# A change to a kernel

A Trainium2 kernel in raw Bass for eight cores. Each change is traced through the code before it is run; then its result is given, and at the end why.

## The inputs

From the reference program:

~~~python
D_MODEL = 1024
BATCH = 8
SEQ = 2048
DEPTH = 2
CHUNK = 64
Q_BLOCK = 128
N_A = DEPTH // 2
N_B = DEPTH - N_A
CONV_W = 3
N_HEADS = 8
QK_NOPE = 128
QK_ROPE = 64
V_HEAD = 128
Q_LORA = 384
KV_LORA = 256
D_FF = 2816
ROPE_THETA = 10000.0
EPS = 1e-6
NEG_INF = -1e30
MAX_POS_OFFSET = 8192
kernel_name = 'yoco_shortconv_mla_convffn'
def setup_inputs(seed: int = 0) -> dict:
    key = jax.random.key(seed)
    ks = jax.random.split(key, 32)
    f32 = jnp.float32
    resid = (2 * DEPTH) ** -0.5
    def w(k, shape, fan_in, extra=1.0):
        return jax.random.normal(k, shape, f32) * (fan_in ** -0.5) * extra
    def gain(k, shape):
        return 1.0 + 0.02 * jax.random.normal(k, shape, f32)
    x = jax.random.normal(ks[0], (BATCH, SEQ, D_MODEL), f32)
    offsets = jax.random.randint(ks[1], (BATCH, 1), 0, MAX_POS_OFFSET, dtype=jnp.int32)
    positions = offsets + jnp.arange(SEQ, dtype=jnp.int32)[None, :]
    return {
        'x': x,
        'positions': positions,
        'attn_norm': gain(ks[2], (DEPTH, D_MODEL)),
        'ffn_norm': gain(ks[3], (DEPTH, D_MODEL)),
        'final_norm': gain(ks[4], (D_MODEL,)),
        'sc_w_in': w(ks[5], (N_A, D_MODEL, 3 * D_MODEL), D_MODEL),
        'sc_conv_w': w(ks[6], (N_A, CONV_W, D_MODEL), CONV_W),
        'sc_w_out': w(ks[7], (N_A, D_MODEL, D_MODEL), D_MODEL, resid),
        'kv_in_norm': gain(ks[8], (D_MODEL,)),
        'w_dkv': w(ks[9], (D_MODEL, KV_LORA), D_MODEL),
        'kv_latent_norm': gain(ks[10], (KV_LORA,)),
        'w_kr': w(ks[11], (D_MODEL, QK_ROPE), D_MODEL),
        'w_uk': w(ks[12], (KV_LORA, N_HEADS * QK_NOPE), KV_LORA),
        'w_uv': w(ks[13], (KV_LORA, N_HEADS * V_HEAD), KV_LORA),
        'w_dq': w(ks[14], (N_B, D_MODEL, Q_LORA), D_MODEL),
        'q_latent_norm': gain(ks[15], (N_B, Q_LORA)),
        'w_uq': w(ks[16], (N_B, Q_LORA, N_HEADS * (QK_NOPE + QK_ROPE)), Q_LORA),
        'w_o': w(ks[17], (N_B, N_HEADS * V_HEAD, D_MODEL), N_HEADS * V_HEAD, resid),
        'ffn_w_up': w(ks[18], (DEPTH, D_MODEL, 2 * D_FF), D_MODEL),
        'ffn_conv_w': w(ks[19], (DEPTH, CONV_W, D_FF), CONV_W),
        'ffn_conv_b': 0.02 * jax.random.normal(ks[20], (DEPTH, D_FF), f32),
        'ffn_w_down': w(ks[21], (DEPTH, D_FF, D_MODEL), D_FF, resid),
    }
~~~

## The kernel

This version passes the check below. Parts that the changes do not touch are left out, as marked.

~~~python
import contextlib
import math
import numpy as np
import concourse.bass as bass
import concourse.mybir as mybir
from concourse.bass_utils import run_bass_kernel_spmd
F32 = mybir.dt.float32
BF16 = mybir.dt.bfloat16
I32 = mybir.dt.int32
ALU = mybir.AluOpType
AF = mybir.ActivationFunctionType
S = 2048
D = 1024
NTT = 4
TT = 512
DFF = 2816
NHC = 22
GRP = 4
NHEAD = 8
EPS = 1e-6
SCALE = 192.0 ** -0.5
TWO_PI = 2.0 * math.pi
C_ATTN = 0
C_FFN = 16
C_FINAL = 32
C_KVIN = 40
C_KVLAT = 48
C_QLAT = 50
C_SCW = 56
C_FCW = 80
C_FCB = 212
C_INVF = 256
C_SIGN = 257
C_BIAS = 258
C_NCOL = 264
SAME_ENG_SYNC = True
class Res:
    __slots__ = ("name", "last_w", "readers")
    def __init__(self, name):
        self.name = name
        self.last_w = None
        self.readers = []
class Op:
    __slots__ = ("eng", "fn", "deps", "dma", "signal", "seq", "waits", "idx")
class Prog:
    ENGS = ("pe", "act", "dve", "pool", "sp")
    def __init__(self):
        self.ops = []
    def add(self, eng, fn, r=(), w=(), dma=None):
        op = Op()
        op.eng = eng
        op.fn = fn
        op.dma = dma
        op.idx = len(self.ops)
        op.signal = False
        op.seq = None
        deps = {}
        for res in r:
            if res.last_w is not None:
                deps[res.last_w] = True
        for res in w:
            if res.last_w is not None:
                deps[res.last_w] = True
            for rd in res.readers:
                deps.setdefault(rd, False)
        deps.pop(op.idx, None)
        op.deps = deps
        for res in r:
            res.readers.append(op.idx)
        for res in w:
            res.last_w = op.idx
            res.readers = []
        self.ops.append(op)
        return op
    def emit(self, nc, block, stack):
# ... lines 76 to 107 left out
        esem = {e: stack.enter_context(nc.semaphore("s_" + e)) for e in self.ENGS}
        dsem = {k: stack.enter_context(nc.semaphore("d_%s" % (k,))) for k in dma_cnt}
        waited = {e: {} for e in self.ENGS}
        per_eng = {e: [] for e in self.ENGS}
        for op, lst in zip(ops, need):
# ... lines 113 to 118 left out
            for key, val in ws.items():
                if waited[op.eng].get(key, 0) >= val:
                    continue
                waited[op.eng][key] = val
                out.append((dsem[key[1]] if key[0] == "d" else esem[key[1]], val))
            op.waits = out
            per_eng[op.eng].append(op)
        def run(eng_name):
            def body(e):
                for op in per_eng[eng_name]:
                    for sem, val in op.waits:
                        e.wait_ge(sem, val)
                    if op.fn is None:
                        continue
                    ins = op.fn(e)
                    if op.dma is not None:
                        ins.then_inc(dsem[op.dma], 16)
                    elif op.signal:
                        ins.then_inc(esem[eng_name], 1)
            return body
        block.tensor(run("pe"))
# ... lines 140 to 144 left out
class Buf:
    BLK = 512
    def __init__(self, nc, stack, name, nbytes):
        self.nbytes = nbytes
        self.h = stack.enter_context(nc.sbuf_tensor("sb_" + name, [128, nbytes // 2], BF16))
        self.b16 = self.h[:, :]
        self.f32 = self.h[:, :].bitcast(F32)
        self.i32 = self.h[:, :].bitcast(I32)
        self.blocks = [Res("%s_%d" % (name, i)) for i in range((nbytes + self.BLK - 1) // self.BLK)]
    def at(self, off, n, dt=BF16, p=(0, 128)):
        sz = 2 if dt == BF16 else 4
        assert off % sz == 0 and off + n * sz <= self.nbytes
        base = self.b16 if dt == BF16 else (self.f32 if dt == F32 else self.i32)
        ap = base[p[0]:p[1], off // sz: off // sz + n]
        return View(ap, self.blocks[off // self.BLK: (off + n * sz + self.BLK - 1) // self.BLK])
class View:
    __slots__ = ("ap", "res")
    def __init__(self, ap, res):
        self.ap = ap
        self.res = res
def flat(items):
    out = []
    for it in items:
        if isinstance(it, (list, tuple)):
            out.extend(flat(it))
        elif isinstance(it, View):
            out.extend(it.res)
        else:
            out.append(it)
    return out
class BankPool:
    def __init__(self, ids):
        self.ids = list(ids)
        self.i = 0
    def next(self):
        b = self.ids[self.i % len(self.ids)]
        self.i += 1
        return b
    def resize(self, n):
        b = self.ids[(self.i - 1) % len(self.ids)] if self.i else -1
        self.ids = list(range(n))
        self.i = (b + 1) % n if b < n else 0
def build(stop_after=None):
    nc = bass.Bass("TRN2", target_bir_lowering=False)
    prog = Prog()
    def add(eng, fn, r=(), w=(), dma=None):
        return prog.add(eng, fn, r=flat(r), w=flat(w), dma=dma)
    def dram(name, shape, dt, kind="ExternalInput"):
        return nc.dram_tensor(name, shape, dt, kind=kind).ap()
    xT_d = dram("xT", [NTT, 128, 8 * TT], F32)
    pos_d = dram("pos", [128, S], I32)
    cst_d = dram("cst", [128, C_NCOL], F32)
    cb_d = dram("cb", [128, 256], F32)
    win_d = dram("w_in", [8, 128, 8 * 3 * 128], F32)
    wout_d = dram("w_out", [8, 128, 8 * 128], F32)
# ... lines 200 to 207 left out
    wo_d = dram("w_o", [8, 128, 8 * 128], F32)
    out_d = dram("outT", [NTT, 128, 8 * TT], F32, kind="ExternalOutput")
    with contextlib.ExitStack() as stack:
        def buf(name, nbytes):
            return Buf(nc, stack, name, nbytes)
        K = 1024
        h = buf("h", 64 * K)
        A = buf("A", 32 * K)
        B = buf("B", 32 * K)
        W1 = buf("W1", 4 * K)
        W2 = buf("W2", 12 * K)
        W3 = buf("W3", 12 * K)
        W4 = buf("W4", 16 * K)
        Dg = buf("Dg", 512 + 8 * K)
        E = buf("E", 19 * K)
        cstb = buf("cst", 4 * C_NCOL)
        cbb = buf("cb", 512)
        sq = buf("sq", 4 * K)
        rsb = buf("rs", 2 * K)
        hal = buf("hal", 64)
        banks = [stack.enter_context(nc.psum_tensor("ps%d" % i, [128, TT], F32)) for i in range(8)]
        PS = [Res("PS%d" % i) for i in range(8)]
        HAL = [Res("HAL%d" % j) for j in range(8)]
        CST = Res("CST")
        CB = Res("CB")
        EPSC = Res("EPSC")
        OUT = [Res("OUT%d" % i) for i in range(16)]
        cst = cstb.f32
        ones = cbb.b16[:, 0:128]
        Jm = cbb.b16[:, 128:256]
        mb = BankPool(range(6))
        nb = BankPool([6, 7])
        def ccol(i):
            return cst[:, i:i + 1]
        ccol_eps = ccol(C_NCOL - 1)
        def H(c, tt, n=1):
            return h.at((tt * 8 + c) * 2 * K, n * TT, F32)
        def As(c, tt):
            return A.at((tt * 8 + c) * K, TT)
        def Bs(r, tt):
            return B.at((r * 4 + tt) * K, TT)
        def wdma(view, in_ap, key, rear=None):
            ap = view.ap if rear is None else rear(view.ap)
            add("pool", lambda e: e.dma_start(out=ap, in_=in_ap, max_dma_last_dim=4096), w=[view], dma=key)
        def sdma(view, in_ap, key, r=()):
            add("sp", lambda e: e.dma_start(out=view.ap, in_=in_ap), r=r, w=[view], dma=key)
        def mm_group(bank, pairs, rres):
            n = len(pairs)
            def fn(e):
                ins = None
                for i, (l, r) in enumerate(pairs):
                    ins = e.matmul(banks[bank][:, :], l, r, start=(i == 0), stop=(i == n - 1))
                return ins
            add("pe", fn, r=rres, w=[PS[bank]])
        sqi = [0]
        class Norm:
            def __init__(self, chunks, src, gcol, dst, nfeat, rs, pool=nb):
                self.pool = pool
                self.n, self.src, self.gcol, self.dst, self.nfeat, self.rs = chunks, src, gcol, dst, nfeat, rs
                self.bank = None
                self.pending = []
            def sq(self, c, n):
                s_ = sqi[0] % 2
                sqi[0] += 1
                v = sq.at(s_ * 2 * K, n * TT)
                s = self.src(c, n)
                add("act", lambda e: e.activation(out=v.ap, in_=s.ap, func=AF.Square), r=[s], w=[v])
                self.pending.append((c, n, v))
            def mm(self):
                if self.bank is None:
                    self.bank = self.pool.next()
                bank = self.bank
                c, n, v = self.pending.pop(0)
                for i in range(n):
                    add("pe", lambda e, i=i: e.matmul(banks[bank][:, :], ones, v.ap[:, i * TT:(i + 1) * TT],
                                                      start=(c + i == 0), stop=(c + i == self.n - 1)),
                        r=[v, CB], w=[PS[bank]])
            def sqmm(self, c, n):
                self.sq(c, n)
                self.mm()
            def fin(self):
                bank, rs = self.bank, self.rs
                add("act", lambda e: e.activation(out=rs.ap, in_=banks[bank][:, :], func=AF.Ln, bias=ccol_eps,
                                                  scale=1.0 / self.nfeat), r=[PS[bank], EPSC], w=[rs])
                add("act", lambda e: e.activation(out=rs.ap, in_=rs.ap, func=AF.Exp, scale=-0.5), r=[rs], w=[rs])
            def scale(self, c):
                s, d, rs = self.src(c, 1), self.dst(c), self.rs
                if self.gcol is None:
                    add("dve", lambda e: e.tensor_tensor(out=d.ap, in0=s.ap, in1=rs.ap, op=ALU.mult),
                        r=[s, rs], w=[d])
                else:
                    add("dve", lambda e: e.scalar_tensor_tensor(
                        out=d.ap, in0=s.ap, scalar=ccol(self.gcol + c), in1=rs.ap, op0=ALU.mult, op1=ALU.mult),
                        r=[s, rs, CST], w=[d])
        rs_h = rsb.at(0, TT, F32)
        def hnorm(tt, gcol, dst):
            return Norm(8, lambda c, n: H(c, tt, n), gcol, lambda c: dst(c, tt), float(D), rs_h)
        add("sp", lambda e: e.dma_start(out=cst[:, :], in_=cst_d[:, :]), w=[CST], dma="cst")
        wdma(View(cbb.b16[:, :], [CB]), cb_d[:, :], "cb")
        for q4 in range(4):
            sdma(H(2 * q4, 0, 2), xT_d[0, :, q4 * 1024:(q4 + 1) * 1024], "x0_%d" % q4)
        add("dve", lambda e: e.memset(ccol_eps, EPS), r=[CST], w=[EPSC])
        def resid(bank, oc, tt):
            hv = H(oc, tt)
            add("dve", lambda e: e.tensor_tensor(out=hv.ap, in0=banks[bank][:, :], in1=hv.ap, op=ALU.add),
                r=[PS[bank], hv], w=[hv])
        def closing(norm, n):
            out = [[] for _ in range(n)]
            def f0():
                norm.mm()
                norm.sq(6, 2)
            def f1():
                norm.mm()
                norm.fin()
            out[0].append(f0)
            out[1].append(f1)
            for c in range(8):
                out[2 + c * (n - 2) // 8].append(lambda c=c: norm.scale(c))
            return out
        def merged(*lists):
            n = max(len(x) for x in lists)
            return [[f for x in lists if i < len(x) for f in x[i]] for i in range(n)]
        def play(fill, i):
            if i < len(fill):
                for f in fill[i]:
                    f()
        def out_tiles(tt, groups, norm, fill=(), sums=(4, 6)):
            for oc in range(8):
                pairs, rr = groups(oc, tt)
                bank = mb.next()
                mm_group(bank, pairs, rr)
                resid(bank, oc, tt)
                play(fill, oc)
                if oc in sums:
                    norm.mm()
                if oc in (3, 5, 7):
                    norm.sq(oc - 3, 2)
        def wout_panel(oc):
            return W4.at(oc * 2 * K, 1024)
        def proj_groups(src):
            def g(oc, tt):
                p = wout_panel(oc)
                wv = p.ap.rearrange("p (k n) -> p k n", k=8)
                return [(wv[:, k, :], src(k, tt).ap) for k in range(8)], [p] + [src(k, tt) for k in range(8)]
            return g
        def mixer0():
            norms = [hnorm(tt, C_ATTN, As) for tt in range(NTT)]
            slots = [W2.at(0, 3072), W2.at(6 * K, 3072), W3.at(0, 3072), W3.at(6 * K, 3072)]
            slot_of = [0, 1, 2, 3, 0, 1, 0, 1]
            def win(j, after=()):
                view = slots[slot_of[j]]
                add("pool", lambda e: e.dma_start(out=view.ap, in_=win_d[j], max_dma_last_dim=4096), r=after,
                    w=[view], dma="win%d" % slot_of[j])
            def xin(tt, after):
                sdma(H(0, tt, 8), xT_d[tt], "x%d" % tt, r=after)
            win(0, [H(0, 0, 2)])
            win(1, [H(4, 0, 2)])
            xin(1, [slots[0]])
            win(2, [slots[1]])
            win(3, [H(0, 1)])
            xin(2, [slots[2]])
            xin(3, [slots[3]])
            wo_view = W4.at(0, 8 * 1024)
            wo3 = wout_d.rearrange("o p n -> p o n")
            add("pool", lambda e: e.dma_start(out=wo_view.ap.rearrange("p (o n) -> p o n", o=8), in_=wo3,
                                              max_dma_last_dim=4096), r=[H(0, NTT - 1)], w=[wo_view], dma="wo0")
            cnt = [0]
            def unit(j, tt, fill=(), paced=False):
                it = cnt[0]
                cnt[0] += 1
                slot = slots[slot_of[j]]
                wv = slot.ap.rearrange("p (k t n) -> p k t n", k=8, t=3)
                bc, bu, bb = mb.next(), mb.next(), mb.next()
                arr = [As(k, tt) for k in range(8)]
                if paced:
                    for k in range(8):
                        for which, bank in ((1, bc), (2, bu), (0, bb)):
                            add("pe", lambda e, k=k, which=which, bank=bank: e.matmul(
                                banks[bank][:, :], wv[:, k, which, :], arr[k].ap, start=(k == 0), stop=(k == 7)),
                                r=[slot, arr[k]], w=[PS[bank]])
                if paced:
                    for f in fill:
                        f()
                for gi, (which, bank) in enumerate(() if paced else ((1, bc), (2, bu), (0, bb))):
                    mm_group(bank, [(wv[:, k, which, :], arr[k].ap) for k in range(8)], [slot] + arr)
                    for f in fill[gi:gi + 1]:
                        f()
                csb = E.at((it % 2) * 2 * K, TT, F32)
                y = E.at((2 + it % 2) * 2 * K, TT, F32)
                m0 = 512 + (it % 3) * 2560
                m = Dg.at(m0, TT, F32)
                mh = Dg.at(m0 - 8, 2, F32)
                ml = Dg.at(m0 + 2040, 2, F32)
                hj = hal.f32[:, 2 * j:2 * j + 2]
                if tt == 0:
                    add("dve", lambda e: e.memset(mh.ap, 0.0), w=[mh])
                else:
                    add("dve", lambda e: e.tensor_copy(out=mh.ap, in_=hj), r=[HAL[j]], w=[mh])
                add("act", lambda e: e.copy(out=csb.ap, in_=banks[bc][:, :]), r=[PS[bc]], w=[csb])
                add("dve", lambda e: e.tensor_tensor(out=m.ap, in0=banks[bu][:, :], in1=csb.ap, op=ALU.mult),
                    r=[PS[bu], csb], w=[m])
                if tt < NTT - 1:
                    add("dve", lambda e: e.tensor_copy(out=hj, in_=ml.ap), r=[ml], w=[HAL[j]])
                def tap(k):
                    return Dg.at(m0 - 8 + 4 * k, TT, F32)
                t0 = tap(0)
                add("dve", lambda e: e.tensor_scalar(out=y.ap, in0=t0.ap, scalar1=ccol(C_SCW + j), scalar2=None,
                                                     op0=ALU.mult), r=[t0, CST], w=[y])
                for k in (1, 2):
                    tk = tap(k)
                    add("dve", lambda e, k=k, tk=tk: e.scalar_tensor_tensor(
                        out=y.ap, in0=tk.ap, scalar=ccol(C_SCW + k * 8 + j), in1=y.ap,
                        op0=ALU.mult, op1=ALU.add), r=[tk, CST, y], w=[y])
                z = Bs(j, tt)
                add("dve", lambda e: e.tensor_tensor(out=z.ap, in0=banks[bb][:, :], in1=y.ap, op=ALU.mult),
                    r=[PS[bb], y], w=[z])
            def squares(n):
                return [lambda c=c: n.sqmm(c, 2) for c in (0, 2, 4, 6)]
            def finish(n):
                n.fin()
                for c in range(8):
                    n.scale(c)
            for f in squares(norms[0]):
                f()
            finish(norms[0])
            no = lambda: None
            def spread(n):
                sc = lambda *cs: (lambda: [n.scale(c) for c in cs])
                q = squares(n)
                return [[q[0], q[1], q[2]], [lambda: (q[3](), n.fin()), no, sc(0, 1, 2, 3)], [no, no, sc(4, 5, 6, 7)], []]
            unit(0, 0, paced=True)
            unit(1, 0)
            for f in squares(norms[1]):
                f()
            finish(norms[1])
            unit(0, 1, paced=True)
            unit(1, 1)
            unit(2, 0)
            unit(2, 1)
            q = squares(norms[2])
            unit(3, 0, [q[0], q[1], q[2]])
            sc2 = lambda *cs: (lambda: [norms[2].scale(c) for c in cs])
            unit(3, 1, [lambda: (q[3](), norms[2].fin()), no, sc2(0, 1, 2, 3)])
            sc2(4, 5, 6, 7)()
            f = spread(norms[3])
            unit(0, 2, f[0], paced=True)
            for j in range(1, 4):
                unit(j, 2, f[j])
            for j in range(4):
                unit(j, 3)
                if j < 2:
                    win(j + 4)
            mb.resize(8)
            for j in range(4, 8):
                for tt in range(NTT):
                    unit(j, tt)
                if j + 2 < 8:
                    win(j + 2)
            mb.resize(6)
            return proj_groups(Bs)
        def ffn(l, opening, closing_):
            groups = [(g0, min(g0 + GRP, NHC)) for g0 in range(0, NHC, GRP)]
            last = len(groups) - 1
            def up_slot(j):
                return W3.at((j % 3) * 4 * K, 2048)
            def dn_slot(gi, n):
                return W4.at((gi % 2) * 8 * K, n * 1024)
            def up_dma(j):
                wdma(up_slot(j), wup_d[l, j], "wup%d" % (j % 3))
            def dn_dma(gi):
                g0, g1 = groups[gi]
                n = g1 - g0
                wdma(dn_slot(gi, n), wdn_d[l, g0:g1].rearrange("j p n -> p j n"), "wdn%d" % (gi % 2),
                     lambda ap: ap.rearrange("p (j n) -> p j n", j=n))
            cnt = [0]
# ... lines 483 to 486 left out
            def drain_silu():
                while slag:
                    slag.pop(0)()
            def drain_lag():
                while lag:
                    lag.pop(0)()
            def up(j, tt, after_first=None, downs=()):
# ... lines 494 to 497 left out
                arr = [As(k, tt) for k in range(8)]
                bg, bv = mb.next(), mb.next()
                mm_group(bg, [(wv[:, k, 0, :], arr[k].ap) for k in range(8)], [slot] + arr)
                if after_first is not None:
                    after_first()
                mm_group(bv, [(wv[:, k, 1, :], arr[k].ap) for k in range(8)], [slot] + arr)
# ... lines 504 to 506 left out
                ab = Bs(((j // GRP) % 2) * 4 + j % GRP, tt)
                add("act", lambda e: e.copy(out=g.ap, in_=banks[bg][:, :]), r=[PS[bg]], w=[g])
                def tap(k):
                    return Dg.at(512 + tt * 2 * K - 8 + 4 * k, TT, F32)
# ... lines 511 to 519 left out
                def silu():
                    add("act", lambda e: e.activation(out=s.ap, in_=y.ap, func=AF.Silu,
                                                      bias=ccol(C_FCB + l * NHC + j)), r=[y, CST], w=[s])
# ... lines 523 to 527 left out
                def gate():
                    add("dve", lambda e: e.tensor_tensor(
                        out=ab.ap, in0=banks[bv][:, :], in1=s.ap, op=ALU.mult), r=[PS[bv], s], w=[ab])
# ... lines 531 to 536 left out
                for _ in range(2):
                    if fillers:
                        fillers.pop(0)()
            def dn_pairs(gis, oc, tt):
                pairs, rr = [], []
                for gi in gis:
                    g0, g1 = groups[gi]
                    slot = dn_slot(gi, g1 - g0)
                    wv = slot.ap.rearrange("p (j n) -> p j n", j=g1 - g0)
                    rr.append(slot)
                    for jj in range(g1 - g0):
                        ab = Bs((gi % 2) * 4 + jj, tt)
                        rr.append(ab)
                        pairs.append((wv[:, jj, oc * 128:(oc + 1) * 128], ab.ap))
                return pairs, rr
            def down(gi, tt, oc):
                pairs, rr = dn_pairs([gi], oc, tt)
                bank = mb.next()
                mm_group(bank, pairs, rr)
                resid(bank, oc, tt)
# ... lines 557 to 588 left out
        def up_prefetch(l):
            for j in range(3):
                wdma(W3.at(j * 4 * K, 2048), wup_d[l, j], "wup%d" % j)
        def opened(norm):
            def f():
                norm.mm()
                norm.sqmm(6, 2)
                norm.fin()
                for c in range(8):
                    norm.scale(c)
            return f
# ... lines 600 to 607 left out
        RTk = B.at(26 * K, TT)
        def wuq_slot(s_):
            return W4.at(4 * K + s_ * 3 * K, 1536)
        def ckv(c, tt):
            return Dg.at((c * 4 + tt) * K, TT)
        def kr(tt):
            return W2.at(8 * K + tt * K, TT)
        def cq(c, tt):
            return W3.at((c * 4 + tt) * K, TT)
        def fold(dst, stage_off, ncol, gcol):
            for k in range(8):
                s = W2.at(stage_off + k * ncol * 4, ncol, F32)
                d = View(dst.ap[:, k * ncol:(k + 1) * ncol], dst.res)
                add("pool", lambda e, s=s, d=d, k=k: e.tensor_scalar(
                    out=d.ap, in0=s.ap, scalar1=ccol(gcol + k), scalar2=None, op0=ALU.mult), r=[s, CST], w=[d])
# ... lines 623 to 634 left out
                def first(pi_=pi_, sl=sl, a=a):
                    sdma(pi_, pos_d[:, sl], "pos")
                    add("dve", lambda e: e.tensor_scalar(out=a.ap, in0=pi_.ap, scalar1=ccol(C_INVF), scalar2=None,
                                                         op0=ALU.mult), r=[pi_, CST], w=[a])
# ... lines 639 to 655 left out
        def ffn0_at(gi, fillers):
            if gi == 0:
                sdma(W2.at(0, 2048, F32), wdkv_d[:, :], "kv0")
                sdma(W2.at(8 * K, 1024, F32), wkr_d[:, :], "kv1")
            elif gi == 1:
                fold(wdkv, 0, 256, C_KVIN)
                fold(wkr, 8 * K, 128, C_KVIN)
                sdma(W2.at(0, 3072, F32), wdq_d[:, :], "kv2")
            elif gi == 2:
                fold(wdq, 0, 384, C_ATTN + 8)
            elif gi == 3:
                fillers.extend(rope_args())
        rope_cnt = [0]
        rs_q = B.at(28 * K, TT, F32)
        rs_k = B.at(30 * K, TT, F32)
        def ffn0_tail(groups):
            def sines():
                for tt in range(NTT):
                    t = T0(tt)
                    add("act", lambda e, t=t: e.activation(out=t.ap, in_=t.ap, func=AF.Sin, bias=ccol(C_BIAS),
                                                           scale=ccol(C_SIGN)), r=[t, CST], w=[t])
# ... lines 677 to 682 left out
            krw = wkr.ap.rearrange("p (k n) -> p k n", k=8)
            def kvq(tt, fill=()):
                arr = [As(k, tt) for k in range(8)]
                base = (E, 0) if tt % 2 == 0 else (B, 16 * K)
                def raw(c, n=1):
                    return base[0].at(base[1] + c * 2 * K, n * TT, F32)
                nq = Norm(3, lambda c, n: raw(2 + c, n), C_QLAT, lambda c: cq(c, tt), 384.0, rs_q, mb)
                nk = Norm(2, raw, C_KVLAT, lambda c: ckv(c, tt), 256.0, rs_k, mb)
                def grp(w, wv, c, dst):
                    bank = mb.next()
                    mm_group(bank, [(wv[:, k, c * 128:(c + 1) * 128], arr[k].ap) for k in range(8)], [w] + arr)
                    add("act", lambda e: e.copy(out=dst.ap, in_=banks[bank][:, :]), r=[PS[bank]], w=[dst])
# ... lines 695 to 710 left out
                def j_sum():
                    b2 = mb.next()
                    add("pe", lambda e: e.matmul(banks[b2][:, :], Jm, tb.ap, start=True, stop=True),
                        r=[tb, CB], w=[PS[b2]])
                    add("dve", lambda e: e.tensor_copy(out=kt.ap[0:64, :], in_=banks[b2][0:64, :]),
                        r=[PS[b2]], w=[kt])
                def first():
                    nq.mm()
                    nk.sq(0, 2)
                    nq.fin()
                def second():
                    nk.mm()
                    nk.fin()
                    j_sum()
# ... lines 725 to 746 left out
            def kr_copy():
                add("sp", lambda e: e.dma_start(out=kr1.ap[hi, :], in_=kr0.ap[lo, :]), r=[kr0], w=[kr1], dma="kr1")
            return lat + [[kr_copy]]
        def mla(lat):
            def pt(i):
                return E.at(i * K, TT)
# ... lines 753 to 765 left out
            QN, KN, VH = 0, 1, 2
            def part(hd, r, lo=0, n=S):
                return B.at(((hd % 2) * 3 + r) * 4 * K + lo * 2, n)
            def qrope(pr, lo=0, n=S):
                return B.at(24 * K + (pr % 2) * 4 * K + lo * 2, n)
            def copy_out(eng, bank, dst):
                if eng == "act":
                    add("act", lambda e: e.copy(out=dst.ap, in_=banks[bank][:, :]), r=[PS[bank]], w=[dst])
                else:
                    add("dve", lambda e: e.tensor_copy(out=dst.ap, in_=banks[bank][:, :]), r=[PS[bank]], w=[dst])
            def wq_of(pr):
                slot = wuq_slot(pr % 2)
                return slot, slot.ap.rearrange("p (k n) -> p k n", k=3)
            def p_qn(hd, tt, pool, eng="dve"):
                slot, wq = wq_of(hd // 2)
                c0 = (hd % 2) * 128
                bank = pool.next()
                mm_group(bank, [(wq[:, k, c0:c0 + 128], cq(k, tt).ap) for k in range(3)],
                         [slot] + [cq(k, tt) for k in range(3)])
                copy_out(eng, bank, part(hd, QN, tt * TT, TT))
            def p_k(hd, tt, pool, eng="dve"):
                bank = pool.next()
                mm_group(bank, [(wukv[:, k, hd * 128:(hd + 1) * 128], ckv(k, tt).ap) for k in range(2)],
                         [wuk] + [ckv(k, tt) for k in range(2)])
                copy_out(eng, bank, part(hd, KN, tt * TT, TT))
            def p_v(hd, tt, pool, eng="dve"):
                bank = pool.next()
                cv = [ckv(k, tt) for k in range(2)]
                def fn(e):
                    ins = None
                    for kb4 in range(4):
                        for k in range(2):
                            ins = e.matmul(banks[bank][:, kb4 * 128:(kb4 + 1) * 128],
                                           cv[k].ap[:, kb4 * 128:(kb4 + 1) * 128],
                                           wuvv[:, k, hd * 128:(hd + 1) * 128], start=(k == 0), stop=(k == 1))
                    return ins
                add("pe", fn, r=[wuv] + cv, w=[PS[bank]])
                copy_out(eng, bank, part(hd, VH, tt * TT, TT))
            def p_rope(pr, tt, which, pool):
                slot, wq = wq_of(pr)
                bank = pool.next()
                c0 = 256 + 128 * which
                mm_group(bank, [(wq[:, k, c0:c0 + 128], cq(k, tt).ap) for k in range(3)],
                         [slot] + [cq(k, tt) for k in range(3)])
                tab = E.at(10 * K + tt * 2 * K, TT, F32) if which == 0 else T0(tt)
                t = (t1, t2)[which]
                add("dve", lambda e: e.tensor_tensor(out=t.ap, in0=banks[bank][:, :], in1=tab.ap, op=ALU.mult),
                    r=[PS[bank], tab], w=[t])
                if which == 1:
                    d = qrope(pr, tt * TT, TT)
                    add("dve", lambda e: e.tensor_tensor(out=d.ap, in0=t1.ap, in1=t2.ap, op=ALU.add),
                        r=[t1, t2], w=[d])
            def head_pieces(hd, tts, pool, eng="dve"):
                out = []
                for tt in tts:
                    for f in (p_k, p_qn, p_v):
                        out.append(lambda f=f, tt=tt: f(hd, tt, pool, eng if f is not p_v else "dve"))
                return out
            def rope_pieces(pr, tts, pool):
                return [lambda tt=tt, w_=w_: p_rope(pr, tt, w_, pool) for tt in tts for w_ in (0, 1)]
            def wuq_next(pr):
                return lambda: wdma(wuq_slot(pr % 2), wuq_d[pr], "wa%d" % (2 + pr % 2))
            def emit_S(hd, qt, kb):
                q0 = qt * TT
                d = kb - 4 * qt
                c0 = 128 * d if d > 0 else 0
                sbk = sb_.next()
                Kh = part(hd, KN, kb * 128, 128)
                kx = (kr0, kr1)[hd % 2]
                kx = View(kx.ap[:, kb * 128:(kb + 1) * 128], kx.res[kb // 2:kb // 2 + 1])
                qn, qr = part(hd, QN, q0 + c0, TT - c0), qrope(hd // 2, q0 + c0, TT - c0)
                def fn(e):
                    e.matmul(banks[sbk][:, c0:TT], Kh.ap, qn.ap, start=True, stop=False)
                    return e.matmul(banks[sbk][:, c0:TT], kx.ap, qr.ap, start=False, stop=True)
                add("pe", fn, r=[Kh, kx, qn, qr], w=[PS[sbk]])
                return sbk
            cur = {}
            todo = []
            def emit_rest(hd, qt, kb, sbk):
                nkb = 4 * qt + 4
                d = kb - 4 * qt
                c0 = 128 * d if d > 0 else 0
                if kb == 0:
                    cur["ob"], cur["lb"] = ob_.next(), lb_.next()
                ob, lb = cur["ob"], cur["lb"]
                if d < 0:
                    p = pt(pt_cnt[0] % 3)
                    pt_cnt[0] += 1
                    add("act", lambda e: e.activation(out=p.ap, in_=banks[sbk][:, :], func=AF.Exp, scale=SCALE),
                        r=[PS[sbk]], w=[p])
                else:
                    p = pt(3 + d)
                    add("act", lambda e: e.activation(out=p.ap[:, c0 + 64:TT], in_=banks[sbk][:, c0 + 64:TT],
                                                      func=AF.Exp, scale=SCALE), r=[PS[sbk]], w=[p])
                    add("act", lambda e: e.activation(out=p.ap[0:64, c0:c0 + 64], in_=banks[sbk][0:64, c0:c0 + 64],
                                                      func=AF.Exp, scale=SCALE), r=[PS[sbk]], w=[p])
                first, last = (kb == 0), (kb == nkb - 1)
                Vh = part(hd, VH, kb * 128, 128)
                add("pe", lambda e: e.matmul(banks[ob][:, c0:TT], Vh.ap, p.ap[:, c0:TT], start=first, stop=last),
                    r=[Vh, p], w=[PS[ob]])
                add("pe", lambda e: e.matmul(banks[lb][:, c0:TT], ones, p.ap[:, c0:TT], start=first, stop=last),
                    r=[CB, p], w=[PS[lb]])
                if last:
                    dst = As(hd, qt)
                    def ln():
                        add("act", lambda e: e.activation(out=rs2.ap, in_=banks[lb][:, :], func=AF.Ln),
                            r=[PS[lb]], w=[rs2])
                    def inv():
                        add("act", lambda e: e.activation(out=rs2.ap, in_=rs2.ap, func=AF.Exp, scale=-1.0),
                            r=[rs2], w=[rs2])
                        add("dve", lambda e: e.tensor_tensor(out=dst.ap, in0=banks[ob][:, :], in1=rs2.ap,
                                                             op=ALU.mult), r=[PS[ob], rs2], w=[dst])
                    todo.extend([None, ln, None, inv])
            t01 = head_pieces(0, (0, 1), mb, "act")
            head = (t01[:5] + rope_pieces(0, (0,), mb) + t01[5:] + rope_pieces(0, (1,), mb)
                    + head_pieces(0, (2,), mb, "act"))
            for i, p in enumerate(head):
                p()
                play(lat, i)
            steps = [(hd, qt, kb) for hd in range(NHEAD) for qt in range(NTT) for kb in range(4 * qt + 4)]
            LOOK = 2
            early, late = head_pieces(0, (3,), mb_) + rope_pieces(0, (2, 3), mb_), []
            sq_ = []
            for j in range(LOOK):
                sq_.append(emit_S(*steps[j]))
            for i, (hd, qt, kb) in enumerate(steps):
                k = i % 40
                if k == 0:
                    nxt = hd + 1
                    late = head_pieces(nxt, range(NTT), mb_) if nxt < NHEAD else []
                    if nxt % 2 == 0 and nxt < NHEAD:
                        late += rope_pieces(nxt // 2, (0, 1), mb_)
                    elif nxt // 2 + 2 < NHEAD // 2:
                        late.append(wuq_next(nxt // 2 + 2))
                    n_early, n_late = len(early), len(late)
                    if hd == NHEAD - 1:
                        for oc in range(8):
                            wdma(wout_panel(oc), wo_d[oc], "wo%d" % oc)
                        up_prefetch(1)
                sbk = sq_.pop(0)
                if i + LOOK < len(steps):
                    sq_.append(emit_S(*steps[i + LOOK]))
                if k < 10:
                    while n_early and n_early - len(early) < (k + 1) * n_early / 9 and early:
                        early.pop(0)()
                    if not n_early and n_late - len(late) < (k + 1) * n_late / 37 and late:
                        late.pop(0)()
                else:
                    lim = (k + 1) * n_late / 37 if not n_early else (k - 9) * n_late / 28
                    while n_late - len(late) < lim and late:
                        late.pop(0)()
                if k == 39:
                    nxt = hd + 1
                    early = rope_pieces(nxt // 2, (2, 3), mb_) if nxt % 2 == 0 and nxt < NHEAD else []
                emit_rest(hd, qt, kb, sbk)
                if todo:
                    f = todo.pop(0)
                    if f is not None:
                        f()
            for t_ in todo:
                if t_ is not None:
                    t_()
            return proj_groups(As)
        def ffn1_tail(groups):
            norms = [hnorm(tt, C_FINAL, H) for tt in range(NTT)]
            def store(tt):
                add("sp", lambda e: e.dma_start(out=out_d[tt], in_=H(0, tt, 8).ap), r=[H(0, tt, 8)], w=[OUT[tt]],
                    dma="o%d" % tt)
            for tt in range(NTT):
                out_tiles(tt, groups, norms[tt], closing(norms[tt - 1], 8) if tt else ())
                if tt > 0:
                    store(tt - 1)
            norms[3].mm()
            norms[3].sqmm(6, 2)
            norms[3].fin()
            for c in range(8):
                norms[3].scale(c)
                if c % 2 == 1:
                    v = H(c - 1, 3, 2)
                    add("sp", lambda e, c=c, v=v: e.dma_start(out=out_d[3, :, (c - 1) * TT:(c + 1) * TT], in_=v.ap),
                        r=[v], w=[OUT[4 + c]], dma="o3_%d" % c)
            add("sp", None, r=OUT, w=[])
        def proj_stage(groups, gcol):
            norms = [hnorm(tt, gcol, As) for tt in range(NTT)]
            for tt in range(NTT):
                out_tiles(tt, groups, norms[tt], closing(norms[tt - 1], 8) if tt else ())
            return opened(norms[3])
        g = mixer0()
        up_prefetch(0)
        op = proj_stage(g, C_FFN)
        lat = ffn(0, op, {"at": ffn0_at, "tail": ffn0_tail})
        g = mla(lat)
        op = proj_stage(g, C_FFN + 8)
        ffn(1, op, {"tail": ffn1_tail})
        with nc.Block() as block:
            prog.emit(nc, block, stack)
    nc._prog_stats = prog.stats
    return nc
def _kchunk(w):
    K, N = w.shape
    return np.ascontiguousarray(w.reshape(K // 128, 128, N).transpose(1, 0, 2))
def _prep_shared(inp):
# ... lines 968 to 970 left out
    def put(col, vec):
        n = vec.shape[0] // 128
        cst[:, col:col + n] = vec.reshape(n, 128).T
    for l in range(2):
        put(C_ATTN + l * 8, inp["attn_norm"][l])
        put(C_FFN + l * 8, inp["ffn_norm"][l])
    put(C_FINAL, inp["final_norm"])
    put(C_KVIN, inp["kv_in_norm"])
    put(C_KVLAT, inp["kv_latent_norm"])
# ... lines 980 to 984 left out
    for l in range(2):
        put(C_FCB + l * NHC, inp["ffn_conv_b"][l])
    half = 32
    inv_freq = (1.0 / (np.float32(10000.0) ** (np.arange(half, dtype=f) / np.float32(half)))).astype(f)
    cst[:, C_INVF] = inv_freq[np.arange(128) % 32]
    sign = np.ones(128, f)
    sign[64:96] = -1.0
    cst[:, C_SIGN] = sign
    cst[0:64, C_BIAS] = np.float32(math.pi / 2)
    sh["cst"] = cst
    cb = np.zeros((128, 256), f)
    cb[:, 0:128] = 1.0
    pp = np.arange(128)
    cb[:, 128:256] = (pp[:, None] % 64 == pp[None, :] % 64).astype(f)
    sh["cb"] = cb
    w_in = _kchunk(inp["sc_w_in"][0])
    w_in = w_in.reshape(128, 8, 3, 8, 128).transpose(3, 0, 1, 2, 4)
    sh["w_in"] = np.ascontiguousarray(w_in).reshape(8, 128, 8 * 3 * 128)
    def panels(w):
        t = _kchunk(w).reshape(128, 8, 8, 128).transpose(2, 0, 1, 3)
        return np.ascontiguousarray(t).reshape(8, 128, 8 * 128)
# ... lines 1006 to 1024 left out
def _prep_core(inp, b):
    x = inp["x"][b]
    xT = np.ascontiguousarray(x.T.reshape(8, 128, NTT, TT).transpose(2, 1, 0, 3)).reshape(NTT, 128, 8 * TT)
    pos = np.ascontiguousarray(np.broadcast_to(inp["positions"][b].astype(np.int32)[None, :], (128, S)))
    return {"xT": xT, "pos": pos}
_NC_CACHE = []
def run(inputs, trace=False):
    inp = {k: np.asarray(v) for k, v in inputs.items()}
    if not _NC_CACHE:
        _NC_CACHE.append(build())
    nc = _NC_CACHE[0]
    sh = _prep_shared(inp)
    in_maps = []
    for b in range(8):
        m = dict(sh)
        m.update(_prep_core(inp, b))
        in_maps.append(m)
    res = run_bass_kernel_spmd(nc, in_maps, core_ids=list(range(8)), trace=trace)
    outs = []
    for b in range(8):
        oT = np.asarray(res.results[b]["outT"]).reshape(NTT, 128, 8, TT)
        outs.append(oT.transpose(0, 3, 2, 1).reshape(S, D))
    return np.stack(outs).astype(np.float32), res
def kernel(**inputs):
    out, _ = run(inputs)
    return out
~~~

## The check

Each version is built for the chip and then run in the instruction-level simulator with its race detector on. The run must end, and the outputs must be finite and agree with the reference within bounds. A version can fail by a data race, a semaphore race, a deadlock, NaN or inf, wrong values, a read of memory that it has not written, or a refusal by the build. The simulator fills memory that was never written with NaN and refuses most reads of bytes that still belong to an earlier tile.

## Change 1, to the kernel above

~~~diff
--- before.py
+++ after.py
@@ -230,6 +230,7 @@
         HAL = [Res("HAL%d" % j) for j in range(8)]
         CST = Res("CST")
         CB = Res("CB")
+        ONE = Res("ONE")
         EPSC = Res("EPSC")
         OUT = [Res("OUT%d" % i) for i in range(16)]
         cst = cstb.f32
@@ -261,7 +262,8 @@
             add("pe", fn, r=rres, w=[PS[bank]])
         sqi = [0]
         class Norm:
-            def __init__(self, chunks, src, gcol, dst, nfeat, rs, pool=nb):
+            def __init__(self, chunks, src, gcol, dst, nfeat, rs, pool=nb, wid=TT):
+                self.wid = wid
                 self.pool = pool
                 self.n, self.src, self.gcol, self.dst, self.nfeat, self.rs = chunks, src, gcol, dst, nfeat, rs
                 self.bank = None
@@ -269,49 +271,53 @@
             def sq(self, c, n):
                 s_ = sqi[0] % 2
                 sqi[0] += 1
-                v = sq.at(s_ * 2 * K, n * TT)
+                W = self.wid
+                v = sq.at(s_ * 2 * K, n * W)
+                vo = v.ap if W == TT else v.ap.rearrange("p (n w) -> p n w", n=n)
                 s = self.src(c, n)
-                add("act", lambda e: e.activation(out=v.ap, in_=s.ap, func=AF.Square), r=[s], w=[v])
+                add("act", lambda e: e.activation(out=vo, in_=s.ap, func=AF.Square), r=[s], w=[v])
                 self.pending.append((c, n, v))
             def mm(self):
                 if self.bank is None:
                     self.bank = self.pool.next()
                 bank = self.bank
                 c, n, v = self.pending.pop(0)
+                W = self.wid
                 for i in range(n):
-                    add("pe", lambda e, i=i: e.matmul(banks[bank][:, :], ones, v.ap[:, i * TT:(i + 1) * TT],
+                    add("pe", lambda e, i=i: e.matmul(banks[bank][:, 0:W], ones, v.ap[:, i * W:(i + 1) * W],
                                                       start=(c + i == 0), stop=(c + i == self.n - 1)),
-                        r=[v, CB], w=[PS[bank]])
+                        r=[v, ONE], w=[PS[bank]])
             def sqmm(self, c, n):
                 self.sq(c, n)
                 self.mm()
             def fin(self):
-                bank, rs = self.bank, self.rs
-                add("act", lambda e: e.activation(out=rs.ap, in_=banks[bank][:, :], func=AF.Ln, bias=ccol_eps,
+                bank, rs, W = self.bank, self.rs, self.wid
+                add("act", lambda e: e.activation(out=rs.ap, in_=banks[bank][:, 0:W], func=AF.Ln, bias=ccol_eps,
                                                   scale=1.0 / self.nfeat), r=[PS[bank], EPSC], w=[rs])
                 add("act", lambda e: e.activation(out=rs.ap, in_=rs.ap, func=AF.Exp, scale=-0.5), r=[rs], w=[rs])
-            def scale(self, c):
+            def scale(self, c, eng="dve"):
                 s, d, rs = self.src(c, 1), self.dst(c), self.rs
                 if self.gcol is None:
                     add("dve", lambda e: e.tensor_tensor(out=d.ap, in0=s.ap, in1=rs.ap, op=ALU.mult),
                         r=[s, rs], w=[d])
                 else:
-                    add("dve", lambda e: e.scalar_tensor_tensor(
+                    add(eng, lambda e: e.scalar_tensor_tensor(
                         out=d.ap, in0=s.ap, scalar=ccol(self.gcol + c), in1=rs.ap, op0=ALU.mult, op1=ALU.mult),
                         r=[s, rs, CST], w=[d])
         rs_h = rsb.at(0, TT, F32)
         def hnorm(tt, gcol, dst):
             return Norm(8, lambda c, n: H(c, tt, n), gcol, lambda c: dst(c, tt), float(D), rs_h)
         add("sp", lambda e: e.dma_start(out=cst[:, :], in_=cst_d[:, :]), w=[CST], dma="cst")
-        wdma(View(cbb.b16[:, :], [CB]), cb_d[:, :], "cb")
-        for q4 in range(4):
-            sdma(H(2 * q4, 0, 2), xT_d[0, :, q4 * 1024:(q4 + 1) * 1024], "x0_%d" % q4)
+        add("dve", lambda e: e.memset(ones, 1.0), w=[ONE])
+        wdma(View(Jm, [CB]), cb_d[:, 128:256], "cb")
+        for q2 in range(2):
+            sdma(H(4 * q2, 0, 4), xT_d[0, :, q2 * 2048:(q2 + 1) * 2048], "x0_%d" % q2)
         add("dve", lambda e: e.memset(ccol_eps, EPS), r=[CST], w=[EPSC])
         def resid(bank, oc, tt):
             hv = H(oc, tt)
             add("dve", lambda e: e.tensor_tensor(out=hv.ap, in0=banks[bank][:, :], in1=hv.ap, op=ALU.add),
                 r=[PS[bank], hv], w=[hv])
-        def closing(norm, n):
+        def closing(norm, n, pool_c=()):
             out = [[] for _ in range(n)]
             def f0():
                 norm.mm()
@@ -321,8 +327,11 @@
                 norm.fin()
             out[0].append(f0)
             out[1].append(f1)
-            for c in range(8):
-                out[2 + c * (n - 2) // 8].append(lambda c=c: norm.scale(c))
+            cs = [c for c in range(8) if c not in pool_c]
+            for c in pool_c:
+                out[2].append(lambda c=c: norm.scale(c, "pool"))
+            for i, c in enumerate(cs):
+                out[2 + i * (n - 2) // len(cs)].append(lambda c=c: norm.scale(c))
             return out
         def merged(*lists):
             n = max(len(x) for x in lists)
@@ -362,9 +371,10 @@
                 sdma(H(0, tt, 8), xT_d[tt], "x%d" % tt, r=after)
             win(0, [H(0, 0, 2)])
             win(1, [H(4, 0, 2)])
-            xin(1, [slots[0]])
+            for q2 in range(2):
+                sdma(H(4 * q2, 1, 4), xT_d[1, :, q2 * 2048:(q2 + 1) * 2048], "x1_%d" % q2, r=[slots[0]])
             win(2, [slots[1]])
-            win(3, [H(0, 1)])
+            win(3, [H(4, 1)])
             xin(2, [slots[2]])
             xin(3, [slots[3]])
             wo_view = W4.at(0, 8 * 1024)
@@ -436,10 +446,8 @@
                 q = squares(n)
                 return [[q[0], q[1], q[2]], [lambda: (q[3](), n.fin()), no, sc(0, 1, 2, 3)], [no, no, sc(4, 5, 6, 7)], []]
             unit(0, 0, paced=True)
-            unit(1, 0)
-            for f in squares(norms[1]):
-                f()
-            finish(norms[1])
+            q = squares(norms[1])
+            unit(1, 0, [no, lambda: (q[0](), q[1]()), lambda: (q[2](), q[3](), finish(norms[1]))])
             unit(0, 1, paced=True)
             unit(1, 1)
             unit(2, 0)
@@ -864,7 +872,7 @@
                 add("pe", lambda e: e.matmul(banks[ob][:, c0:TT], Vh.ap, p.ap[:, c0:TT], start=first, stop=last),
                     r=[Vh, p], w=[PS[ob]])
                 add("pe", lambda e: e.matmul(banks[lb][:, c0:TT], ones, p.ap[:, c0:TT], start=first, stop=last),
-                    r=[CB, p], w=[PS[lb]])
+                    r=[ONE, p], w=[PS[lb]])
                 if last:
                     dst = As(hd, qt)
                     def ln():
@@ -927,23 +935,78 @@
                     t_()
             return proj_groups(As)
         def ffn1_tail(groups):
-            norms = [hnorm(tt, C_FINAL, H) for tt in range(NTT)]
+            norms = [hnorm(tt, C_FINAL, H) for tt in range(NTT - 1)]
+            HW = TT // 2
             def store(tt):
                 add("sp", lambda e: e.dma_start(out=out_d[tt], in_=H(0, tt, 8).ap), r=[H(0, tt, 8)], w=[OUT[tt]],
                     dma="o%d" % tt)
-            for tt in range(NTT):
-                out_tiles(tt, groups, norms[tt], closing(norms[tt - 1], 8) if tt else ())
+            def Hh(c, half, n=1):
+                v = H(c, 3, n)
+                ap = v.ap.rearrange("p (n w) -> p n w", n=n)[:, :, half * HW:(half + 1) * HW]
+                per = len(v.res) // (2 * n)
+                res = [v.res[(2 * i + half) * per + k] for i in range(n) for k in range(per)]
+                if n == 1:
+                    ap = v.ap[:, half * HW:(half + 1) * HW]
+                return View(ap, res)
+            def half_norm(half):
+                return Norm(8, lambda c, n: Hh(c, half, n), C_FINAL, lambda c: Hh(c, half), float(D),
+                            rsb.at(half * 2 * HW * 2, HW, F32), wid=HW)
+            pool_c = ()
+            def scales(norm, cs):
+                for c in cs:
+                    norm.scale(c, "pool" if c in pool_c else "dve")
+            def half_tile(half, norm, fill):
+                for oc in range(8):
+                    pairs, rr = groups(oc, 3)
+                    pairs = [(a, b[:, half * HW:(half + 1) * HW]) for a, b in pairs]
+                    bank = mb.next()
+                    n = len(pairs)
+                    def fn(e, pairs=pairs, bank=bank, n=n):
+                        ins = None
+                        for i, (a, b) in enumerate(pairs):
+                            ins = e.matmul(banks[bank][:, 0:HW], a, b, start=(i == 0), stop=(i == n - 1))
+                        return ins
+                    add("pe", fn, r=rr, w=[PS[bank]])
+                    hv = Hh(oc, half)
+                    add("dve", lambda e, bank=bank, hv=hv: e.tensor_tensor(
+                        out=hv.ap, in0=banks[bank][:, 0:HW], in1=hv.ap, op=ALU.add), r=[PS[bank], hv], w=[hv])
+                    play(fill, oc)
+                    if oc in (4, 6):
+                        norm.mm()
+                    if oc in (3, 5, 6, 7):
+                        c0 = {3: 0, 5: 2, 6: 4, 7: 6}[oc]
+                        norm.sq(c0, 2)
+                        if oc == 7:
+                            norm.mm()
+            for tt in range(NTT - 1):
+                out_tiles(tt, groups, norms[tt], closing(norms[tt - 1], 8, pool_c) if tt else ())
                 if tt > 0:
                     store(tt - 1)
-            norms[3].mm()
-            norms[3].sqmm(6, 2)
-            norms[3].fin()
-            for c in range(8):
-                norms[3].scale(c)
-                if c % 2 == 1:
-                    v = H(c - 1, 3, 2)
-                    add("sp", lambda e, c=c, v=v: e.dma_start(out=out_d[3, :, (c - 1) * TT:(c + 1) * TT], in_=v.ap),
-                        r=[v], w=[OUT[4 + c]], dma="o3_%d" % c)
+            na, nb2 = half_norm(0), half_norm(1)
+            fill = closing(norms[2], 8, pool_c)
+            half_tile(0, na, fill)
+            store(2)
+            def a_end():
+                na.mm()
+                na.fin()
+            half_tile(1, nb2, [[], [a_end], [], [lambda: scales(na, (6, 0))], [lambda: scales(na, (7, 1))],
+                               [lambda: scales(na, (2,))], [lambda: scales(na, (3,))], []])
+            scales(na, (4, 5))
+            o3 = out_d[3].rearrange("p (c n) -> p c n", c=8)
+            def store_half(half, c, n, key, eng):
+                v = Hh(c, half, n)
+                add(eng, lambda e: e.dma_start(out=o3[:, c:c + n, half * HW:(half + 1) * HW], in_=v.ap),
+                    r=[v], w=[OUT[4 + key]], dma="o3_%d" % key)
+            nb2.mm()
+            nb2.fin()
+            store_half(0, 0, 8, 0, "sp")
+            scales(nb2, (6, 0, 7, 1))
+            store_half(1, 0, 2, 1, "sp")
+            scales(nb2, (2, 3))
+            store_half(1, 2, 2, 2, "sp")
+            scales(nb2, (4, 5))
+            store_half(1, 4, 2, 3, "sp")
+            store_half(1, 6, 2, 4, "sp")
             add("sp", None, r=OUT, w=[])
         def proj_stage(groups, gcol):
             norms = [hnorm(tt, gcol, As) for tt in range(NTT)]
~~~

### Trace

1. Hunks in order.
 - New `ONE = Res("ONE")`.
 - `Norm` gains `wid` (default `TT`). `sq`, `mm` and `fin` use W columns, `mm` reads `ONE` instead of `CB`, and `scale` takes an engine.
 - `ones` comes from a DVE memset. The cb DMA writes `Jm` only. The x0 load becomes two DMAs with keys x0_0 and x0_1.
 - `closing` gains `pool_c=()`.
 - x tile 1 loads as keys x1_0 and x1_1, and `win(3, [H(4, 1)])` replaces `H(0, 1)`.
 - norms[1] is issued inside `unit(1, 0)`.
 - The attention row sums read `ONE`.
 - `ffn1_tail`: tile 3 is split into two 256-column halves, with new views `Hh`, norms `na` and `nb2`, halves of `rsb`, and keys o3_0 to o3_4.

2. Constants. `ones` is `cbb.b16[:, 0:128]`, bytes 0–255. The DMA writes `Jm`, bytes 256–511, from `cb_d[:, 128:256]`, which is [128,128] on both sides. The cast from F32 to BF16 is issued from "pool", where the Trainium skill (DMA page) puts casts. Does every reader of `ones` wait for the memset? `Norm.mm` has `r=[v, ONE]` and `emit_rest` has `r=[ONE, p]`. `j_sum` reads `Jm` under `CB`. The host also put 1.0 in those columns, so the value is unchanged. A reader in lines left out that names `CB` would come on PE after norms[0], whose first matmul already waited on the memset. No printed reader is left uncovered.

3. Start-up loads. `H(4*q2, 0, 4)` is 2048 fp32, 8 KiB at offset 0 or 8 KiB. `xT_d[0, :, q2*2048:(q2+1)*2048]` has the same 2048 columns, so chunks 0–3 and 4–7 are whole. `win(0)` reads `H(0,0,2)` and waits on x0_0. `win(1)` reads `H(4,0,2)` and waits on x0_1. Tile 1 works the same way at offset 16 KiB, both halves with `r=[slots[0]]`. Is there a cycle? The pool queue is cb, win0, win1, win2, then win3 waiting on x1_1. The sp queue is x0_0, x0_1, x1_0 and x1_1 waiting on win0, then x2 waiting on win2 and x3 waiting on win3. Every wait names an op added earlier, so no cycle exists. Each new key carries one DMA, so a wait for 16 can be met only by that DMA. `win(4)` later rewrites slot 0 and finds both x1 DMAs in its `readers`.

4. `unit(1, 0, [no, ...])`. It is not paced, so `for f in fill[gi:gi+1]` plays `no` after bank bc, q[0] and q[1] after bu, and q[2], q[3] and `finish` after bb. `q` is rebound to `squares(norms[2])` later; could the lambdas pick up that one? They run inside this `unit` call, before the rebinding. Each `sqmm` queues a square and two matmuls; chunks 0, 2, 4, 6 give start at 0 and stop at 7. The bank comes from `nb` (6 or 7), while `mb` holds 0–5. `unit(0, 1)` reads `As(k, 1)`, now written by `finish` earlier in program order. ACT does the squares before the `csb` copy, and these wait only on x tile 1, earlier PE work and ACT's own earlier squares, none of which needs that copy.

5. `Norm` at full width. With W = TT, `vo` is `v.ap`, the slices are 0:512, and the behaviour is as before. `nq` and `nk` pass `mb` as the seventh argument, still `pool`. `closing` with an empty `pool_c` gives `cs` = 0..7 and indices 2 + i*6//8 = 2,2,3,4,5,5,6,7, the same list as before. No Pool `scalar_tensor_tensor` is ever issued, because `pool_c = ()` in `ffn1_tail` too.

6. `Hh`. `H(c, 3, n)` starts at (24+c)*2048 bytes, a multiple of 512, and spans 4n blocks. `per` = 4n/2n = 2. For n=1, half 1 takes indices 2 and 3, bytes 1024–2047 of the chunk. For n=2, half 0 takes 0, 1, 4, 5, and half 1 takes 2, 3, 6, 7. For n=8 the last is (14+1)*2+1 = 31. The access pattern is [128, n, 256] with chunk step 512 fp32, so the blocks match the bytes exactly. The top is chunk 31, ending at 64 KiB, the size of `h`.

7. Half-width squares. `v = sq.at(s_*2K, 512)` is 1 KiB. `vo` is [128, 2, 256], equal in shape to the source. `mm` reads flat columns 0:256 and 256:512, chunks c and c+1. `rs` for half 0 is `rsb` bytes 0–1023. For half 1 the offset is 1*2*256*2 = 1024, ending at 2048, the buffer's size. norms[2] uses all of `rsb`; does `na.fin` overwrite it early? Its scales are added in fills 2–7 of the first half tile, and `na.fin` is added in the second tile and waits for them as readers of the first two blocks. `nb2.fin` does the same on the other two.

8. Pending order in `half_tile(0)`. norms[2] enters with (4) pending. Fill 0 does its mm and `sq(6,2)`; fill 1 does its mm and `fin`. Then for `na`: oc 3 sq(0), oc 4 mm(0), oc 5 sq(2), oc 6 mm(2) then sq(4), oc 7 sq(6) then mm(4). Each square follows the residuals of its two chunks: (4,5) after oc 5 and (6,7) after oc 7. Slots alternate a, b, a, b. sq(4) reuses a after mm(0), and sq(6) reuses b after mm(2). `a_end` then does mm(6), stop at chunk 7, and `fin`. The second half tile leaves (6), done by `nb2.mm()`. No square is overwritten before its matmul.

9. Banks. `nb` alternates over five norms: x, y, x for norms 0–2, y for `na`, x for `nb2`. `nb2` starts at oc 4 of the second half, long after norms[2]'s `fin`, and `PS[bank]` orders them. `na` is read by `fin` at oc 1, before `nb2` begins. The 256-column products each use one whole `mb` bank with `start=(i == 0)`. The Trainium skill (PSUM page) says the first matmul clears bits over the whole bank. Only one group is open per bank, so nothing else is cleared.

10. `half_tile` closures. `fn` binds `pairs`, `bank` and `n` as defaults, and the residual binds `bank` and `hv`. `groups(oc, 3)` is called twice per oc. The body of that function in `ffn` is left out, but `dn_pairs`, which is printed, has no state, and its right operand is [128,512], legally sliced to 256. Widths match: PSUM 0:256, `Hh` 256 columns.

11. Scales and stores. `na` scales 6,0 / 7,1 / 2 / 3 / 4,5, each chunk once, all after `na.fin`. Their bytes are half 0, while the residuals of the second tile touch half 1. `nb2` scales 6,0,7,1 / 2,3 / 4,5, each once. Stores of half 1 are (0,2) after 0,1; (2,2) after 2,3; (4,2) after 4,5; and (6,2), whose chunks 6 and 7 were scaled first. Half 0 is stored as 8 chunks after its last scale. `r=[v]` makes each wait on the writers of exactly those blocks. DRAM regions are `o3[:, c:c+n, half*256:...]`: 2048 + 4*512 = 4096 columns, with no overlap.

12. Is the half-0 store against DVE scaling of half 1 a race? The DMA reads columns 0–255 of every chunk, while DVE writes columns 256–511. The bytes interleave but never coincide. Only a detector that compared enclosing ranges would object. The earlier version stored column slices of `out_d[3]` concurrently, whose enclosing DRAM ranges also overlap, though that says nothing certain about SBUF. Completion: `OUT[4..8]` and `OUT[0..2]` are all read by the last sp op, and `OUT` has 16 entries.

13. Weighing. No step found a missing order, stale byte, wrong shape or cycle. The riskiest new access is the strided half view in `Hh`, closed by `res = [v.res[(2 * i + half) * per + k] ...]`, which names exactly the two blocks per chunk that the view covers. The remaining doubt is `emit`, which is not printed, and the treatment of interleaved regions. The forecast is a pass.

Verdict before the run: it passes the check (chance of passing: 90 in 100).

### Result

The version passed the check.

## Why change 1 passed

A near version was refused by the build:

~~~text
ValueError: I-15332: Engine Pool is invalid for TensorScalarPtr instruction. Must be DVE. A scalar_tensor_tensor runs only on the Vector engine (DVE), and the compiler refuses the program. Use nc.vector.scalar_tensor_tensor
  line 1024, in build: prog.emit(nc, block, stack)
  line 142, in emit: block.gpsimd(run("pool"))
  line 133, in body: ins = op.fn(e)
  line 304, in <lambda>: add(eng, lambda e: e.scalar_tensor_tensor(
~~~

From that version to this one:

~~~diff
--- before.py
+++ after.py
@@ -952,5 +952,5 @@
                 return Norm(8, lambda c, n: Hh(c, half, n), C_FINAL, lambda c: Hh(c, half), float(D),
                             rsb.at(half * 2 * HW * 2, HW, F32), wid=HW)
-            pool_c = (6, 7)
+            pool_c = ()
             def scales(norm, cs):
                 for c in cs:
~~~

The easiest place to break was the new engine argument of `scale`. Its gain branch now runs `add(eng, lambda e: e.scalar_tensor_tensor(`, and both `closing` (`norm.scale(c, "pool")`) and `scales` in `ffn1_tail` can pass "pool". The final norms use `C_FINAL`, so `gcol` is not None and that branch is the one taken.

The rule comes from the message, not from a skill page: `scalar_tensor_tensor` runs only on the Vector engine. In the near version `pool_c = (6, 7)` sent chunks 6 and 7 of the closing norms, and of the half norms through `scales`, to the Pool engine. The build stopped in `block.gpsimd(run("pool"))`, at that `add(eng, ...)` line. Here `pool_c = ()` leaves the loop `for c in pool_c` empty and makes `scales` choose "dve" each time. Every other caller keeps the default `eng="dve"`.

The half-width tile is sound too. `res = [v.res[(2 * i + half) * per + k] ...]` with `per` = 2 names exactly the two 512-byte blocks that each 256-column fp32 half covers. Each store therefore waits for its own scales, and half 0 and half 1 share no bytes. The near version was refused at build, so its timing and values were not run.

On a chip. No chip run of this version is shown, and a pass in the simulator leaves that open.

The trace in hindsight. The forecast was right. Step 5 decided it: "No Pool `scalar_tensor_tensor` is ever issued, because `pool_c = ()`". It did not say that such an op would be refused, and step 13 named `Hh` as the riskiest access instead. Recounted: closing indices 2,2,3,4,5,5,6,7; last block 31; rs offset 1024; stores 2048 + 4*512 = 4096 columns. Step 13 is wrong that `emit` "is not printed": its wait loop and `run` are printed, and only parts of it are left out. Step 3's queue lists omit the `cst` DMA, first on sp, and `wo0`, which follows `win3` on pool and waits for x3; neither makes a cycle. The pass settles step 12's doubt about interleaved halves for this checker only, and likewise the doubt over the left-out lines of `emit`. Step 2's unseen `CB` readers and step 10's unseen `groups` rested on left-out lines.

To carry over. When a helper gains an engine argument, follow every caller's value to the instruction it issues and check that the engine accepts it: here `scalar_tensor_tensor` is refused on Pool, and only an empty `pool_c` kept it off.
